# A change to a kernel

A Trainium2 kernel in raw Bass. Each change is traced through the code before it is run; then its result is given, and at the end why.

## The inputs

From the reference program:

~~~python
D_MODEL = 1024
BATCH = 1
SEQ = 512
DEPTH = 2
N_MIXERS = 2
N_NSA_LAYERS = (DEPTH + N_MIXERS - 1) // N_MIXERS
N_DIFF_LAYERS = DEPTH // N_MIXERS
REL_BUCKETS = 32
REL_MAX_DIST = 128
N_BIAS_MAPS = 16
NSA_HEADS = 16
NSA_GROUPS = 4
NSA_HPG = NSA_HEADS // NSA_GROUPS
NSA_HEAD_DIM = D_MODEL // NSA_HEADS
NSA_WIDTH = NSA_HEADS * NSA_HEAD_DIM
NSA_KV = NSA_GROUPS * NSA_HEAD_DIM
CMP_BLOCK = 32
CMP_STRIDE = 16
CMP_HIDDEN = 2 * NSA_HEAD_DIM
SEL_BLOCK = 64
SEL_TOPK = 8
WINDOW = 512
NSA_QBLOCK = 64
NSA_SPLIT_SIZES = [NSA_WIDTH] + [NSA_KV] * 6 + [3 * NSA_HEADS, NSA_WIDTH]
NSA_IN = sum(NSA_SPLIT_SIZES)
DIFF_HEADS = 8
DIFF_HALF = D_MODEL // (2 * DIFF_HEADS)
DIFF_VDIM = 2 * DIFF_HALF
DIFF_WIDTH = DIFF_HEADS * DIFF_VDIM
DIFF_IN = 4 * DIFF_WIDTH
DIFF_QBLOCK = 128
NEG = -1e30
BIG = 1e9
EPS = 1e-6
N_A_LAYERS = DEPTH // 2
N_B_LAYERS = DEPTH - N_A_LAYERS
HEAD_DIM = 64
RWKV_HEADS = D_MODEL // HEAD_DIM
DECAY_LORA = 64
AAA_LORA = 64
GATE_LORA = 160
def setup_inputs(seed=0):
    out = dict(first_inputs(seed))
    for name, value in second_inputs(seed + 1).items():
        if name != "x":
            out[name + "_2"] = value
    return out
def setup_inputs(seed=0):
    import zlib
    import numpy as np
    out = dict(_drawn_inputs(seed))
    spreads = {}
    factors = {'w_decay1_2': 8.0, 'w_decay2_2': 8.0, 'gn_b_2': 5.724, 'sinks_2': 8.0, 'conv_b_2': 5.84}
    for name, (base, spread) in spreads.items():
        noise = np.random.default_rng([zlib.crc32(name.encode()), seed]).standard_normal(out[name].shape)
        drawn = base * np.exp(spread * noise) if base else spread * noise
        out[name] = __import__('jax').numpy.asarray(drawn.astype(out[name].dtype))
    for name, factor in factors.items():
        out[name] = (out[name] * factor).astype(out[name].dtype)
    return out
~~~

## The kernel

This version passes the check below. Parts that the changes do not touch are left out, as marked.

~~~python
from contextlib import ExitStack
import numpy as np
import concourse.bass as bass
from concourse import mybir
ALU = mybir.AluOpType
ACT = mybir.ActivationFunctionType
AX = mybir.AxisListType.X
F32 = mybir.dt.float32
BF16 = mybir.dt.bfloat16
F32R = mybir.dt.float32r
P = 128
T = 512
NT = T // P
D = 1024
KD = D // P
NEG = -1e30
EPS = 1e-6
HEADS, GROUPS, HPG, DH = 16, 4, 4, 64
# ... lines 19 to 21 left out
NCP = 32
CMP_K = CMP_BLOCK * DH // P
# ... lines 24 to 31 left out
BLK = 32
# ... lines 33 to 41 left out
    for part in range(3):
# ... lines 43 to 69 left out
V_SUBLN = 176
V_CONV = 184
N_VEC = V_CONV + 2 * 176
# ... lines 73 to 78 stand in the diff
        words = 52496
        self.arena_base = -(-nc.sbuf_base // 32) * 32
        ctx.enter_context(nc.sbuf_tensor("arena", [P, words], F32))
        self.buffers = 0
        self.words = words
        self.ps = ctx.enter_context(nc.psum_tensor("ps", [P, 8, 512], F32))
        self.at = 0
        self.x = self.take(NT, D)
        self.uT_at = self.at
        self.uT = self.take(KD, T)
# ... lines 89 to 96 stand in the diff
        self.post_g = self.take(D)
        self.stat_at = self.at
        self.stat = self.take(256)
# ... lines 100 to 105 left out
        self.ident = self.const[:, C_IDENT:C_IDENT + P]
        self.proj_ready = self.sem("proj_ready")
        self.proj_taken = self.sem("proj_taken")
        self.groups = 0
        self.raw_arrived = [self.sem(f"raw_arrived{r}") for r in range(self.RAW)]
# ... lines 111 to 113 left out
        self.loads = []
        self.splits = []
        self.hi_issued = self.lo_issued = 0
        self.slots_done = 0
        self.stage_done = self.sem("stage_done")
        self.dve_step = self.sem("dve_step")
        self.act_step = self.sem("act_step")
# ... lines 121 to 126 stand in the diff
        self.next_g_arrived = self.sem("next_g_arrived")
        self.norms = self.uhis = self.repeats = 0
# ... lines 129 to 143 stand in the diff
    def take(self, *shape, at=None):
        n = int(np.prod(shape))
        if at is None:
            at = self.at
            self.at += n + -n % 8
        assert at + n <= self.words, (at + n, self.words)
        self.buffers += 1
        v = self.nc.alloc_sbuf_tensor_at(f"buffer{self.buffers}", [P, n], F32, offset=self.arena_base + 4 * at)[:]
        if len(shape) == 2:
            v = v.rearrange("p (a b) -> p a b", a=shape[0])
        if len(shape) == 3:
            v = v.rearrange("p (a b c) -> p a b c", a=shape[0], b=shape[1])
        return v
    def take_r(self, name, a, b, at=None):
        if at is None:
            at = self.at
            self.at += a * b
        assert at + a * b <= self.words, (at + a * b, self.words)
        return self.nc.alloc_sbuf_tensor_at(name, [P, a, b], F32R, offset=self.arena_base + 4 * at)[:]
# ... lines 163 to 167 left out
    def release(self, ld, sem, value):
        self.loads[ld][4] = (sem, value)
    def release_slot(self, ld):
        self.slots_done += 1
        self.release(ld, self.slot_done, self.slots_done)
    def whole(self, ld):
        k, n = self.loads[ld][1:3]
# ... lines 175 to 181 stand in the diff
        pe.wait_ge(self.hi_ready, self.loads[ld][3] + 1)
    def wait_lo(self, pe, ld):
        pe.wait_ge(self.lo_ready, self.loads[ld][3] + 1)
    def fetch(self, sp, ld):
        src, k, n, _, _ = self.loads[ld]
        if ld >= self.RAW:
            _, _, _, part, release = self.loads[ld - self.RAW]
            if part is None:
                sp.wait_ge(*release)
            else:
                sp.wait_ge(self.lo_ready, part + 1)
        sp.dma_start(self.whole(ld)[0:src.shape[0]], src).then_inc(self.raw_arrived[ld % self.RAW], 16)
    def split_hi(self, act, upto):
        while self.hi_issued < len(self.splits) and self.splits[self.hi_issued] <= upto:
            part = self.hi_issued
# ... lines 197 to 205 stand in the diff
        while self.lo_issued < len(self.splits) and self.splits[self.lo_issued] <= upto:
            part = self.lo_issued
# ... lines 208 to 215 stand in the diff
        g = self.groups
        self.groups += n
        return g
    def warm_up(self):
# ... lines 220 to 229 stand in the diff
        if g >= 4:
            pe.wait_ge(self.proj_taken, g - 3)
class Steps:
    def __init__(self, eng, sem):
        self.eng, self.sem, self.n = eng, sem, 0
    def __call__(self, ins):
        self.n += 1
        ins.then_inc(self.sem, 1)
        self.eng.wait_ge(self.sem, self.n)
def w_cols(w, c0, n):
    return w.rearrange("(k p) m -> p k m", p=P)[:, :, c0:c0 + n]
def project_features(env, pe, ld, rhs, g, cols=P, ready=None):
# ... lines 242 to 249 left out
        nc.tensor.matmul(out, hi[:, k, :], rhs[0][:, k, :], start=(k == 0), stop=False)
        nc.tensor.matmul(out, hi[:, k, :], rhs[1][:, k, :], start=False, stop=False)
    env.wait_lo(pe, ld)
# ... lines 253 to 259 stand in the diff
    width = n // banks
    def out(i, b):
        return env.ps[:, 2 * i + b, :] if banks == 2 else env.ps[:, 4 + i, 0:n]
    def highs(index, i):
        hi = env.parts(lds[index])[0]
        for k in range(m):
            for part in range(2):
                for b in range(banks):
                    nc.tensor.matmul(out(i, b), lhs[part][:, index * m + k, i * P:(i + 1) * P],
                                     hi[:, k, b * width:(b + 1) * width],
                                     start=(index + k == 0 and part == 0), stop=False)
    def lows(index, i):
        lo = env.parts(lds[index])[1]
        for k in range(m):
            for b in range(banks):
                stop = index * m + k == kd - 1
                mm = nc.tensor.matmul(out(i, b), lhs[0][:, index * m + k, i * P:(i + 1) * P],
                                      lo[:, k, b * width:(b + 1) * width], start=False, stop=stop)
                if stop:
# ... lines 279 to 288 stand in the diff
        env.wait_lo(pe, lds[index])
# ... lines 290 to 302 stand in the diff
    for k in range(0, kd, m):
        lds.append(env.load(w_cols(w, c0, n)[:, k:k + m, :]))
        if k + m < kd:
# ... lines 306 to 309 left out
def load_features(env, w, c0, n, cols=P):
    out = []
    for c in range(c0, c0 + n, cols):
        ld = env.load(w_cols(w, c, cols))
# ... lines 314 to 319 left out
        self.env = env
# ... lines 321 to 328 left out
class Setup(Stage):
    def __init__(self, env):
        super().__init__(env)
        self.bias = env.take(HEADS, T, at=env.words - HEADS * T)
# ... lines 333 to 349 left out
        env, io, nc = self.env, self.env.io, self.env.nc
# ... lines 351 to 353 left out
        for part in range(3):
# ... lines 355 to 373 left out
    def tensor(self, pe):
        env, nc = self.env, self.env.nc
# ... lines 376 to 378 left out
        for n in range(6):
            size = [128, 56, 88, 88, 88, 88][n]
            tr = nc.tensor.transpose(env.ps[:, n // 4, (n % 4) * P:(n % 4) * P + size], self.rows[0:size, n, :],
# ... lines 382 to 384 left out
        env, nc = self.env, self.env.nc
# ... lines 386 to 394 left out
        env, nc = self.env, self.env.nc
# ... lines 396 to 404 left out
        for part in range(3):
# ... lines 406 to 415 left out
        env, nc = self.env, self.env.nc
# ... lines 417 to 424 left out
class Renorm:
    def __init__(self, env, g_row, u):
        self.env, self.g_row, self.u = env, g_row, u
        self.rms_n = env.norms - NT * env.repeats
        self.n, self.hi_n, self.g_n = env.norms, env.uhis, env.norms // NT + 1
# ... lines 430 to 432 left out
        self.un = env.big.rearrange("p (t d) -> p t d", t=NT)
        self.ssq, self.rms, self.rstd = env.stat[:, 0:4], env.stat[:, 4:8], env.stat[:, 8:12]
    def fetch(self, pool):
        env = self.env
# ... lines 437 to 453 stand in the diff
        for k in range(KD):
            tr = nc.tensor.transpose(env.ps[:, 2 * i + k // 4, (k % 4) * P:(k % 4 + 1) * P],
                                     self.un[:, i, k * P:(k + 1) * P], env.ident)
        tr.then_inc(env.un_turned, 1)
    def turned(self, i):
        return self.env.ps[:, 2 * i:2 * i + 2, :].rearrange("p b (k t) -> p (b k) t", t=P)
    def high(self, act, i):
        env, nc = self.env, self.env.nc
        act.wait_ge(env.un_turned, self.n + i + 1)
        nc.scalar.activation(self.u[0][:, :, i * P:(i + 1) * P], self.turned(i),
                             ACT.Copy).then_inc(env.uhi_ready if len(self.u) == 2 else env.uT_ready, 1)
    def low(self, dve, i):
        env, nc = self.env, self.env.nc
        if len(self.u) == 2:
            dve.wait_ge(env.uhi_ready, self.hi_n + i + 1)
            nc.vector.tensor_tensor(self.u[1][:, :, i * P:(i + 1) * P], self.turned(i),
                                    self.u[0][:, :, i * P:(i + 1) * P].bitcast(F32),
                                    ALU.subtract).then_inc(env.uT_ready, 1)
    def wait(self, pe):
        pe.wait_ge(self.env.uT_ready, self.n + NT)
class Norm(Stage):
    def __init__(self, env, g_row, u, x_arrived):
        super().__init__(env)
        self.norm, self.x_arrived = Renorm(env, g_row, u), x_arrived
    def gpsimd(self, pool, step):
        self.norm.fetch(pool)
# ... lines 480 to 493 stand in the diff
        for i in range(NT):
            self.norm.turn(pe, i)
        self.norm.wait(pe)
class NormAgain(Stage):
    def __init__(self, env, norm):
        super().__init__(env)
        self.norm = norm
# ... lines 501 to 506 left out
    def tensor(self, pe):
        for i in range(NT):
            self.norm.turn(pe, i)
        self.norm.wait(pe)
class Output(Stage):
    def __init__(self, env, w_out, g_row, oT, o=None, z=None, kd=KD, following=None):
        super().__init__(env)
# ... lines 514 to 616 stand in the diff
        self.m, self.setup = m, setup
        w = env.io["nsa_w_in"][0]
        width = GROUPS * DH
        self.q = load_features(env, w, 0, D)
# ... lines 621 to 630 left out
        env, nc = self.env, self.env.nc
        u = self.m.u
        for ld, g in self.q + self.kvc:
# ... lines 634 to 636 left out
        for keys, (lds, g) in self.branches:
# ... lines 638 to 640 left out
        ld, g = self.gates
        project_tokens(env, pe, [ld], u, g)
        for ld, g in self.z:
# ... lines 644 to 655 left out
    def scalar(self, act, step):
        env, nc, m = self.env, self.env.nc, self.m
        env.split_hi(act, self.q[0][0])
        for j, (ld, g) in enumerate(self.q):
            env.split_hi(act, ld + 1)
            act.wait_ge(env.proj_ready, g + 1)
            nc.scalar.activation(m.qT[:, j, :], env.bank(g), ACT.Copy, scale=DH ** -0.5).then_inc(env.proj_taken, 1)
        for j, (ld, g) in enumerate(self.kvc):
            env.split_hi(act, ld + 1)
            dst = (m.kcT, m.vcT)[j // 2]
            act.wait_ge(env.proj_ready, g + 1)
# ... lines 667 to 672 left out
        for (keys, (lds, g)), (kT, v) in zip(self.branches, ((m.ksT, m.vs), (m.kwT, m.vw))):
# ... lines 674 to 685 left out
        ld, g = self.gates
# ... lines 687 to 691 left out
        for k, (ld, g) in enumerate(self.z):
# ... lines 693 to 696 left out
class NsaCompress(Stage):
# ... lines 698 to 716 left out
    def tensor(self, pe):
        env, nc, m = self.env, self.env.nc, self.m
        pe.wait_ge(m.small_arrived, 16 * 5)
        for kv in range(2):
            tr = nc.tensor.transpose(env.ps[:, 4, kv * CMP_K:(kv + 1) * CMP_K], m.pe_rows[0:CMP_K, kv, :],
# ... lines 722 to 724 left out
        for kv, src in enumerate((m.kcT, m.vcT)):
            for k in range(CMP_K):
# ... lines 727 to 731 left out
                bias = nc.tensor.matmul(env.ps[:, 5, 2 * kv:2 * kv + 2],
# ... lines 733 to 746 left out
    def scalar(self, act, step):
        env, nc, m = self.env, self.env.nc, self.m
        act.wait_ge(self.hid_bias_taken, 1)
        for kv in range(2):
            act.wait_ge(self.hid_ready, kv + 1)
            nc.scalar.activation(m.hid[:, kv, 0:GROUPS * NC], env.ps[:, 6 + kv, 0:GROUPS * NC], ACT.Silu,
                                 bias=m.hid_bias[:, 2 * kv:2 * kv + 1]).then_inc(self.hid_taken, 1)
    def vector(self, dve, step):
        env, nc, m = self.env, self.env.nc, self.m
# ... lines 756 to 776 left out
        env, nc, m = self.env, self.env.nc, self.m
# ... lines 778 to 817 left out
        env, nc, m = self.env, self.env.nc, self.m
# ... lines 819 to 831 left out
        env, nc, m = self.env, self.env.nc, self.m
# ... lines 833 to 835 left out
        def take(i):
            dve.wait_ge(self.bias_ready, i + 1)
            if i >= 2:
                dve.wait_ge(self.p_ready, i - 1)
            nc.vector.tensor_copy(m.sc[:, i % 2, :], env.ps[:, 6, :]).then_inc(self.bias_taken, 1)
            dve.wait_ge(self.bias_taken, i + 1)
            dve.wait_ge(self.s_ready, i + 1)
            for odd in range(2):
                part = m.sc[:, i % 2, :].rearrange("p (h two c) -> p h two c", two=2, c=NCP)[:, :, odd, :]
                add = nc.vector.tensor_tensor(part, env.ps[:, 7 - 5 * odd, 0:256].rearrange("p (h c) -> p h c", c=NCP),
                                              part, ALU.add)
            add.then_inc(self.s_taken, 1)
            dve.wait_ge(self.s_taken, i + 1)
# ... lines 849 to 886 left out
        env, nc, m = self.env, self.env.nc, self.m
# ... lines 888 to 896 left out
        def turn(u):
            i = self.units[u][0]
            pe.wait_ge(self.p_ready, u + 1)
            if u >= 3:
                self.copied(pe, u - 3)
            for kt in range(i + 1):
                tr = nc.tensor.transpose(env.ps[:, 3 + u % 3, kt * P:(kt + 1) * P], m.p[:, u % 4, kt * P:(kt + 1) * P],
                                         env.ident)
            tr.then_inc(self.pT_ready, 1)
# ... lines 906 to 931 left out
        env, nc, m = self.env, self.env.nc, self.m
# ... lines 933 to 963 left out
        env, nc, m = self.env, self.env.nc, self.m
# ... lines 965 to 1004 left out
        def take(*shape):
            nonlocal at
            v = env.take(*shape, at=at)
            at += int(np.prod(shape))
            return v
        self.bias = bias
# ... lines 1011 to 1040 left out
        self.nmax, self.psum, self.scale = small(16), small(16), small(16)
# ... lines 1042 to 1045 left out
    def __init__(self, env, at=None):
        self.env, self.at = env, env.area if at is None else at
# ... lines 1048 to 1054 left out
        take = Area(env)
        self.bias = bias
        self.qT, self.kT, self.v = take(KD, T), take(KD, T), take(NT, D)
        self.u = [env.take_r("diff_u_hi", KD, T, at=env.uT_at), env.take_r("diff_u_lo", KD, T, at=take.at)]
        self.oT = [env.take_r("diff_o_hi", KD, T, at=env.area), env.take_r("diff_o_lo", KD, T, at=env.area + KD * T)]
# ... lines 1060 to 1066 left out
        self.nmax, self.psum, self.scale, self.inv = small(6), small(6), small(6), small(8)
# ... lines 1068 to 1085 left out
        env, u = self.env, self.m.u
        for ld, g in self.qk:
            project_features(env, pe, ld, u, g)
        lds, g = self.v
        project_tokens(env, pe, lds, u, g)
        for ld, g in self.z:
            project_features(env, pe, ld, u, g)
    def scalar(self, act, step):
        env, nc, m = self.env, self.env.nc, self.m
        env.split_hi(act, self.qk[0][0])
        for j, (ld, g) in enumerate(self.qk):
# ... lines 1097 to 1100 left out
        lds, g = self.v
# ... lines 1102 to 1106 left out
        for k, (ld, g) in enumerate(self.z):
# ... lines 1108 to 1136 left out
        env, nc, m = self.env, self.env.nc, self.m
# ... lines 1138 to 1146 left out
        def turn(u):
            i = self.units[u][0]
            pe.wait_ge(self.a_ready, u + 1)
            if u >= 2:
                pe.wait_ge(self.pT_copied, u - 1)
            for kt in range(i + 1):
                tr = nc.tensor.transpose(env.ps[:, 4 + u % 2, kt * P:(kt + 1) * P],
                                         m.p[:, 2 * (u % 3), kt * P:(kt + 1) * P], env.ident)
            tr.then_inc(self.pT_ready, 1)
# ... lines 1156 to 1174 left out
        env, nc, m = self.env, self.env.nc, self.m
# ... lines 1176 to 1195 left out
        env, nc, m = self.env, self.env.nc, self.m
# ... lines 1197 to 1217 left out
        def take(b):
            dve.wait_ge(self.pv_done, 4 * b + 4)
            nc.vector.tensor_tensor(
                m.o[:, self.units[4 * b][0], 512 * (b % 2):512 * (b % 2) + 512].rearrange("p (u d) -> p u d", d=P),
                env.ps[:, 6 + b % 2, :].rearrange("p (u d) -> p u d", d=P),
                m.inv[:, 4 * (b % 2):4 * (b % 2) + 4].unsqueeze(2).to_broadcast([P, 4, P]),
                ALU.mult).then_inc(self.o_taken, 1)
# ... lines 1225 to 1249 left out
        self.ms_ready, self.rstd_ready = env.sem("subln_ms"), env.sem("subln_rstd")
# ... lines 1251 to 1255 left out
        env, nc, m = self.env, self.env.nc, self.m
# ... lines 1257 to 1266 left out
class FfnUp(Stage):
# ... lines 1268 to 1271 left out
        self.lds = []
        self.g0 = env.groups
# ... lines 1274 to 1281 left out
        env, nc = self.env, self.env.nc
        for n, ld in enumerate(self.lds):
# ... lines 1284 to 1289 left out
    def scalar(self, act, step):
        env, nc, m = self.env, self.env.nc, self.m
# ... lines 1292 to 1300 left out
        for j in range(FT):
            for half in range(2):
# ... lines 1303 to 1308 left out
                nc.scalar.activation(m.conv[:, 2 * (j % 2) + half, :], env.bank(g), ACT.Identity,
                                     scale=self.col(2, half, j), bias=self.col(3, half, j)).then_inc(self.scaled, 1)
# ... lines 1311 to 1318 left out
    def vector(self, dve, step):
        env, nc, m = self.env, self.env.nc, self.m
# ... lines 1321 to 1325 left out
        def act_lo(j):
            dve.wait_ge(self.act_hi_ready, j + 1)
            nc.vector.tensor_tensor(m.act[1][:, j, :], m.gelu[:, j % 2, :], m.act[0][:, j, :].bitcast(F32),
                                    ALU.subtract).then_inc(self.act_done, 1)
        for j in range(FT):
            for half in range(2):
# ... lines 1332 to 1336 left out
                nc.vector.scalar_tensor_tensor(c[:, 2:T], env.bank(g)[:, 0:T - 2], self.col(0, half, j), c[:, 2:T],
                                               ALU.mult, ALU.add).then_inc(env.proj_taken, 1)
# ... lines 1339 to 1351 left out
        take = Area(env, env.big_at)
# ... lines 1353 to 1355 left out
        take = Area(env)
# ... lines 1357 to 1362 left out
        self.nmax, self.psum, self.esink, self.scale = take(16), take(16), take(16), take(16)
        self.o = env.big.rearrange("p (t d) -> p t d", t=NT)
class KvProject(Stage):
    def __init__(self, env, m, g_row):
        super().__init__(env)
        self.again = Renorm(env, g_row, m.u)
# ... lines 1369 to 1373 left out
    def tensor(self, pe):
        env = self.env
        for ld, g in self.keys:
            project_features(env, pe, ld, self.m.u, g)
        project_tokens(env, pe, self.values[0], self.m.u, self.values[1], elsewhere=len(self.keys))
    def gpsimd(self, pool, step):
        self.again.fetch(pool)
# ... lines 1381 to 1387 stand in the diff
        for j, (ld, g) in enumerate(self.keys):
            env.split_hi(act, ld + 1)
            act.wait_ge(env.proj_ready, g + 1)
# ... lines 1391 to 1394 left out
            cp.then_inc(env.proj_taken, 1)
        lds, g = self.values
        env.split_hi(act, lds[-1] + 1)
        for i in range(NT):
            act.wait_ge(env.proj_ready, g + i + 1)
            nc.scalar.activation(m.v[:, i, :], env.ps[:, 4 + i, 0:256], ACT.Copy).then_inc(env.proj_taken, 1)
        env.split_hi(act, lds[-1] + 2)
class SwaProject(Stage):
# ... lines 1403 to 1411 left out
        for ld, g in self.q:
            project_features(self.env, pe, ld, self.m.u, g)
    def scalar(self, act, step):
        env, nc = self.env, self.env.nc
        env.split_hi(act, self.q[0][0])
        for j, (ld, g) in enumerate(self.q):
            env.split_hi(act, ld + 1)
            act.wait_ge(env.proj_ready, g + 1)
# ... lines 1420 to 1422 left out
            cp.then_inc(env.proj_taken, 1)
# ... lines 1424 to 1429 left out
class SwaAttend(Attend):
# ... lines 1431 to 1435 left out
    def tensor(self, pe):
        env, nc, m = self.env, self.env.nc, self.m
# ... lines 1438 to 1446 left out
        def turn(u):
            i = self.units[u][0]
            pe.wait_ge(self.p_ready, u + 1)
            if u >= 3:
                pe.wait_ge(self.pT_copied, u - 2)
            for kt in range(1 + (i > 0)):
                tr = nc.tensor.transpose(env.ps[:, 3 + u % 3, kt * P:(kt + 1) * P], m.p[:, u % 3, kt * P:(kt + 1) * P],
                                         env.ident)
            tr.then_inc(self.pT_ready, 1)
# ... lines 1456 to 1473 left out
    def scalar(self, act, step):
        env, nc, m = self.env, self.env.nc, self.m
        n_units = len(self.units)
        def exp(u):
# ... lines 1478 to 1483 left out
            nc.scalar.activation(m.p[:, u % 3, 0:n], m.s[:, u % 3, 0:n], ACT.Exp, scale=-1.0,
                                 bias=m.nmax[:, u % 16:u % 16 + 1],
                                 accum_out=m.psum[:, u % 16:u % 16 + 1]).then_inc(self.p_ready, 1)
# ... lines 1487 to 1494 left out
    def vector(self, dve, step):
        env, nc, m = self.env, self.env.nc, self.m
        n_units = len(self.units)
        band = env.const[:, C_BAND:C_BAND + 2 * P]
        def bias(u):
# ... lines 1500 to 1513 left out
        def combine(b):
            at, h0 = 8 * (b % 2), 8 * (b % 2)
            dve.wait_ge(self.s_biased, 8 * b + 8)
            nc.vector.tensor_tensor(m.esink[:, at:at + 8], m.nmax[:, at:at + 8], m.sinks[:, h0:h0 + 8],
                                    ALU.add).then_inc(self.esum_ready, 1)
# ... lines 1519 to 1533 left out
class RwkvMemory:
    def __init__(self, env):
# ... lines 1536 to 1545 stand in the diff
        self.sg = take(2, T)
        self.mixes = [[env.take_r("mix0_hi", KD, T, at=env.big_at), env.take_r("mix0_lo", KD, T, at=slot(4))],
                      [env.take_r("mix1_hi", KD, T, at=slot(2)), env.take_r("mix1_lo", KD, T, at=slot(3))]]
        self.oT = [env.take_r("rwkv_o_hi", KD, T, at=env.uT_at), env.take_r("rwkv_o_lo", KD, T, at=slot(2))]
        self.z = self.decay
        core = Area(env, env.uT_at)
        self.ring = []
        for _ in range(2):
            ring = {"ab": core(4, P), "ak": core(4, P), "rs": core(8, P), "tok": core(2, 2, P)}
# ... lines 1555 to 1564 left out
        take = Area(env, env.stat_at + 64)
# ... lines 1566 to 1579 left out
class RwkvProject(Stage):
# ... lines 1581 to 1599 left out
    def vector(self, dve, step):
        env, nc, m = self.env, self.env.nc, self.m
        step(nc.vector.tensor_scalar(m.xx[:, :, 0:1], env.uT[:, :, 0:1], -1.0, None, ALU.mult))
        def low(n, k):
            dve.wait_ge(self.mix_hi_ready, KD * n + k + 1)
            nc.vector.tensor_tensor(m.mixes[n % 2][1][:, k, :], env.pair_tmp[:, k % 2, :],
                                    m.mixes[n % 2][0][:, k, :].bitcast(F32), ALU.subtract).then_inc(self.mix_ready, 1)
# ... lines 1607 to 1622 left out
        env, nc, m = self.env, self.env.nc, self.m
        for n, lds in enumerate(([self.w1], self.k, [self.a1], self.r, self.g1)):
# ... lines 1625 to 1630 left out
        for (ld, g), hid in zip(self.second, (m.tanh_w, m.hid_a)):
# ... lines 1632 to 1636 left out
    def scalar(self, act, step):
        env, nc, m = self.env, self.env.nc, self.m
        def high(n, k):
            if n >= 2 and k == 0:
                act.wait_ge(env.proj_ready, self.last[n - 2] + 1)
            act.wait_ge(self.mixed, KD * n + k + 1)
            nc.scalar.activation(m.mixes[n % 2][0][:, k, :], env.pair_tmp[:, k % 2, :],
                                 ACT.Copy).then_inc(self.mix_hi_ready, 1)
        def take(entry, dst, func, rows=P):
            ld, g = entry
            env.split_hi(act, ld + 1)
            act.wait_ge(env.proj_ready, g + 1)
            nc.scalar.activation(dst, env.bank(g)[0:rows, :], func).then_inc(env.proj_taken, 1)
# ... lines 1650 to 1670 left out
        lds, g = self.v
# ... lines 1672 to 1677 left out
        for (ld, g), dst, col in zip(self.second, (m.decay, m.a), (V_B, V_B + 8)):
            for k in range(KD):
                act.wait_ge(env.proj_ready, g + k + 1)
                nc.scalar.activation(dst[:, k, :], env.bank(g + k), ACT.Sigmoid,
                                     bias=env.vec[:, col + k:col + k + 1]).then_inc(env.proj_taken, 1)
# ... lines 1683 to 1694 left out
        env, nc, m = self.env, self.env.nc, self.m
# ... lines 1696 to 1714 left out
        env, nc, m = self.env, self.env.nc, self.m
# ... lines 1716 to 1731 left out
        env, nc, m = self.env, self.env.nc, self.m
# ... lines 1733 to 1759 left out
        env, nc, m = self.env, self.env.nc, self.m
# ... lines 1761 to 1789 left out
        env, nc, m = self.env, self.env.nc, self.m
        c = DECAY_SCALE
        step(nc.scalar.activation(m.coef, m.mid, ACT.Exp, scale=-c))
        nc.scalar.activation(m.epos, m.mid, ACT.Exp, scale=c).then_inc(self.cols_ready, 1)
# ... lines 1794 to 1801 left out
        env, nc, m = self.env, self.env.nc, self.m
# ... lines 1803 to 1817 left out
class RwkvCore(Stage):
    QUADS = [(c, pr) for c in range(NT) for pr in range(KD // 2)]
    HALF = len(QUADS) // 2
# ... lines 1821 to 1835 left out
        first = ("ab", "ak", "T", "G2", "Z")
# ... lines 1837 to 1848 left out
        for index, key in enumerate(self.order):
# ... lines 1850 to 1873 left out
        env, nc, m = self.env, self.env.nc, self.m
        mmul = nc.tensor.matmul
        for index, (name, n) in enumerate(self.order):
# ... lines 1877 to 1970 left out
        m, ps = self.m, self.banks(("dg", n))
# ... lines 1972 to 1979 left out
        env, nc, m = self.env, self.env.nc, self.m
# ... lines 1981 to 2033 left out
        env, nc, m = self.env, self.env.nc, self.m
# ... lines 2035 to 2083 left out
        for ring in self.m.ring:
# ... lines 2085 to 2130 left out
        self.lds = [env.load(g2[0:P].unsqueeze(1), split=False), env.load(g2[P:160].unsqueeze(1), split=False)]
        self.g0 = env.group(KD)
        for ld in self.lds:
# ... lines 2134 to 2139 left out
        env, nc, m = self.env, self.env.nc, self.m
        def turn(i):
            if i >= 2:
                pe.wait_ge(self.y_copied, i - 1)
            for k in range(KD):
                tr = nc.tensor.transpose(env.ps[:, 4 + 2 * (i % 2) + k // 4, (k % 4) * P:(k % 4 + 1) * P],
                                         m.kk[:, k, i * P:(i + 1) * P], env.ident)
            tr.then_inc(self.y_turned, 1)
        turn(0)
        turn(1)
        for ld in self.lds:
# ... lines 2151 to 2161 left out
        env, nc, m = self.env, self.env.nc, self.m
# ... lines 2163 to 2175 left out
        env, nc, m = self.env, self.env.nc, self.m
# ... lines 2177 to 2314 left out
~~~

## The check

Each version is built for the chip and then run in the instruction-level simulator with its race detector on. The run must end, and the outputs must be finite and agree with the reference within bounds. A version can fail by a data race, a semaphore race, a deadlock, NaN or inf, wrong values, a read of memory that it has not written, or a refusal by the build. The simulator fills memory that was never written with NaN and refuses most reads of bytes that still belong to an earlier tile. The race detector takes semaphore waits and drains, with what follows from them, as order. Queue order serves between TensorE's matmuls and transposes, except in the row-tile case below; on another engine it does not order a compute instruction's write after an earlier compute instruction's read, whatever the distance. It also counts as data races, when nothing orders them, two engines on one PSUM bank and 32-partition quadrant, reads included; two matmuls from different row tiles of one tiling mode into one bank and quadrant; and two Pool instructions in which different Q7 cores both read or both write the same 16 partitions, the cores being counted from each operand's start partition. A wait on an engine's compute instruction covers its earlier compute instructions. Most reads of SBUF or PSUM bytes last written under another tensor's name are refused, padding included.

## Change 1, to the kernel above

~~~diff
--- before.py
+++ after.py
@@ -73,6 +73,7 @@
 WARM_UP = 16
 class Env:
     RAW = 3
+    PARTS = 3
     SLOT = 1024
     def __init__(self, nc, ctx, io):
         self.nc, self.ctx, self.io = nc, ctx, io
@@ -89,8 +90,8 @@
         self.big_at = self.at
         self.big = self.take(NT * D)
         self.raw = self.take(self.RAW, self.SLOT)
-        self.part_hi = self.take_r("weights_hi", 2, self.SLOT)
-        self.part_lo = self.take_r("weights_lo", 2, self.SLOT)
+        self.part_hi = self.take_r("weights_hi", self.PARTS, self.SLOT)
+        self.part_lo = self.take_r("weights_lo", self.PARTS, self.SLOT)
         self.const = self.take(N_CONST)
         self.vec = self.take(N_VEC)
         self.post_g_at = self.at
@@ -121,6 +122,7 @@
         self.pool_step = self.sem("pool_step")
         self.rms_ready = self.sem("rms_ready")
         self.un_ready = self.sem("un_ready")
+        self.rstd_ready = self.sem("rstd_ready")
         self.un_turned = self.sem("un_turned")
         self.uhi_ready = self.sem("uhi_ready")
         self.uT_ready = self.sem("uT_ready")
@@ -129,15 +131,14 @@
         self.next_g = self.pair_tmp.rearrange("p a b -> p (a b)")
         self.eps, self.sqrt_junk = self.stat[:, 12:13], self.stat[:, 13:14]
         self.tr_ready = self.sem("tr_ready")
-        self.oT_ready = self.sem("oT_ready")
+        self.oT_even_ready, self.oT_odd_ready = self.sem("oT_even_ready"), self.sem("oT_odd_ready")
         self.otmp_ready, self.oT_hi_ready = self.sem("otmp_ready"), self.sem("oT_hi_ready")
         self.yrms_ready = self.sem("yrms_ready")
         self.g_arrived = self.sem("g_arrived")
         self.outs = 0
         self.trs = 0
-        self.ots = 0
+        self.ots = self.otmps = 0
         self.stored = self.sem("stored")
-        self.x_edge_added = self.sem("x_edge_added")
         self.x_added = self.sem("x_added")
     def sem(self, name):
         return self.ctx.enter_context(self.nc.semaphore(name))
@@ -175,7 +176,7 @@
         return self.raw[:, ld % self.RAW, 0:k * n].rearrange("p (k n) -> p k n", k=k)
     def parts(self, ld):
         k, n, part = self.loads[ld][1:4]
-        return [ring[:, part % 2, 0:k * n].rearrange("p (k n) -> p k n", k=k) for ring in (self.part_hi, self.part_lo)]
+        return [ring[:, part % self.PARTS, 0:k * n].rearrange("p (k n) -> p k n", k=k) for ring in (self.part_hi, self.part_lo)]
     def wait_whole(self, eng, ld):
         eng.wait_ge(self.raw_arrived[ld % self.RAW], 16 * (ld // self.RAW + 1))
     def wait_hi(self, pe, ld):
@@ -197,9 +198,9 @@
             ld = self.splits[part]
             n = self.loads[ld][1] * self.loads[ld][2]
             self.wait_whole(act, ld)
-            if part >= 2:
-                act.wait_ge(*self.loads[self.splits[part - 2]][4])
-            self.nc.scalar.activation(self.part_hi[:, part % 2, 0:n], self.raw[:, ld % self.RAW, 0:n],
+            if part >= self.PARTS:
+                act.wait_ge(*self.loads[self.splits[part - self.PARTS]][4])
+            self.nc.scalar.activation(self.part_hi[:, part % self.PARTS, 0:n], self.raw[:, ld % self.RAW, 0:n],
                                       ACT.Copy).then_inc(self.hi_ready, 1)
             self.hi_issued += 1
     def split_lo(self, pool, upto):
@@ -208,8 +209,8 @@
             ld = self.splits[part]
             n = self.loads[ld][1] * self.loads[ld][2]
             pool.wait_ge(self.hi_ready, part + 1)
-            self.nc.gpsimd.tensor_tensor(self.part_lo[:, part % 2, 0:n], self.raw[:, ld % self.RAW, 0:n],
-                                         self.part_hi[:, part % 2, 0:n].bitcast(F32),
+            self.nc.gpsimd.tensor_tensor(self.part_lo[:, part % self.PARTS, 0:n], self.raw[:, ld % self.RAW, 0:n],
+                                         self.part_hi[:, part % self.PARTS, 0:n].bitcast(F32),
                                          ALU.subtract).then_inc(self.lo_ready, 1)
             self.lo_issued += 1
     def group(self, n=1):
@@ -220,10 +221,7 @@
         for _ in range(WARM_UP):
             self.nc.tensor.matmul(self.ps[:, 7, :], self.hot[:, 0:P], self.hot[:, 0:512], start=True, stop=True)
     def wait_x(self, eng, n, i):
-        if i in (0, NT - 1):
-            eng.wait_ge(self.x_edge_added, 2 * n + 1 + (i > 0))
-        else:
-            eng.wait_ge(self.x_added, (NT - 2) * n + i)
+        eng.wait_ge(self.x_added, NT * n + i + 1)
     def bank(self, g):
         return self.ps[:, g % 4, :]
     def wait_bank(self, pe, g):
@@ -253,7 +251,7 @@
     for k in range(KD):
         mm = nc.tensor.matmul(out, lo[:, k, :], rhs[0][:, k, :], start=False, stop=(k == KD - 1))
     mm.then_inc(env.proj_ready, 1)
-def project_tokens(env, pe, lds, lhs, g, kd=KD, elsewhere=0):
+def project_tokens(env, pe, lds, lhs, g, kd=KD, elsewhere=0, turns=None, ending=None):
     nc = env.nc
     m, n = env.loads[lds[0]][1:3]
     banks = -(-n // 512)
@@ -279,10 +277,31 @@
                     mm.then_inc(env.proj_ready, 1)
         if i == NT - 1 and index < len(lds) - 1:
             mm.then_inc(env.slot_done, 1)
+    def both(index, i):
+        env.wait_lo(pe, lds[index])
+        highs(index, i)
+        lows(index, i)
     if g > elsewhere:
         pe.wait_ge(env.proj_taken, g - elsewhere)
-    apart = len(lds) - 2 if banks == 2 else len(lds)
-    for index in range(apart):
+    first, apart = 0, len(lds) - env.PARTS if banks == 2 else len(lds)
+    if turns:
+        first = 3
+        turns.turn(pe, 0)
+        turns.turn(pe, 1)
+        k = 2
+        for index, i in ((0, 0), (0, 1), (0, 2), (1, 0), (1, 1), (1, 2), (2, 0),
+                         (0, 3), (1, 3), (2, 1), (2, 2), (2, 3)):
+            if i == 0:
+                turns.wait_turned(pe, index)
+            if (index, i) == (0, 3):
+                turns.wait_banks(pe)
+            both(index, i)
+            if k < KD:
+                turns.turn(pe, k)
+                k += 1
+    for index in range(first, apart):
+        if turns:
+            turns.wait_turned(pe, index)
         env.wait_hi(pe, lds[index])
         for i in range(NT):
             highs(index, i)
@@ -290,13 +309,13 @@
         for i in range(NT):
             lows(index, i)
     if apart < len(lds):
-        a, b = apart, apart + 1
-        env.wait_lo(pe, lds[a])
-        for index, i in ((a, 0), (a, 1), (a, 2), (b, 0), (a, 3), (b, 1), (b, 2), (b, 3)):
-            if (index, i) == (b, 0):
-                env.wait_lo(pe, lds[b])
-            highs(index, i)
-            lows(index, i)
+        a, b, c = range(apart, len(lds))
+        if turns:
+            turns.wait_turned(pe, c)
+        for index, i in ((a, 0), (b, 0), (a, 1), (c, 0), (b, 1), (c, 1), (a, 2), (b, 2), (c, 2), (a, 3), (b, 3), (c, 3)):
+            both(index, i)
+            if ending and (index, i) == (b, 3):
+                ending()
 def load_tokens(env, w, c0, n, kd=KD):
     m = env.SLOT // n
     lds = []
@@ -437,17 +456,26 @@
         pool.dma_start(env.next_g, self.g_row.partition_broadcast(P)).then_inc(env.next_g_arrived, 16)
     def square(self, act, step, i):
         env, nc = self.env, self.env.nc
-        step(nc.scalar.activation(self.un[:, i, :], env.x[:, i, :], ACT.Square, accum_out=self.ssq[:, i:i + 1]))
+        step(nc.scalar.activation(env.uT[:, :, i * P:(i + 1) * P], env.x[:, i, :].rearrange("p (k t) -> p k t", t=P),
+                                  ACT.Square, accum_out=self.ssq[:, i:i + 1]))
         nc.scalar.activation(self.rms[:, i:i + 1], self.ssq[:, i:i + 1], ACT.Sqrt, scale=1.0 / D,
                              bias=env.eps).then_inc(env.rms_ready, 1)
-    def scale(self, dve, step, i, again=False):
+    def scale(self, dve, i):
         env, nc = self.env, self.env.nc
-        if not again:
-            dve.wait_ge(env.rms_ready, self.rms_n + i + 1)
-            step(nc.vector.reciprocal(self.rstd[:, i:i + 1], self.rms[:, i:i + 1]))
         dve.wait_ge(env.next_g_arrived, 16 * self.g_n)
         nc.vector.scalar_tensor_tensor(self.un[:, i, :], env.x[:, i, :], self.rstd[:, i:i + 1], env.next_g,
                                        ALU.mult, ALU.mult).then_inc(env.un_ready, 1)
+    def gain(self, dve, i):
+        env, nc = self.env, self.env.nc
+        dve.wait_ge(env.next_g_arrived, 16 * self.g_n)
+        nc.vector.tensor_tensor(self.un[:, i, :], env.x[:, i, :], env.next_g, ALU.mult)
+    def invert(self, dve, i):
+        dve.wait_ge(self.env.rms_ready, self.rms_n + i + 1)
+        self.env.nc.vector.reciprocal(self.rstd[:, i:i + 1], self.rms[:, i:i + 1]).then_inc(self.env.rstd_ready, 1)
+    def unit(self, act, i):
+        act.wait_ge(self.env.rstd_ready, self.rms_n + i + 1)
+        self.env.nc.scalar.activation(self.un[:, i, :], self.un[:, i, :], ACT.Copy,
+                                      scale=self.rstd[:, i:i + 1]).then_inc(self.env.un_ready, 1)
     def turn(self, pe, i):
         env, nc = self.env, self.env.nc
         pe.wait_ge(env.un_ready, self.n + i + 1)
@@ -480,14 +508,18 @@
         self.env.split_lo(pool, 1)
     def scalar(self, act, step):
         act.wait_ge(self.x_arrived, 16)
+        self.norm.square(act, step, 0)
         for i in range(NT):
-            self.norm.square(act, step, i)
+            if i + 1 < NT:
+                self.norm.square(act, step, i + 1)
+            self.norm.unit(act, i)
         self.env.split_hi(act, 1)
         for i in range(NT):
             self.norm.high(act, i)
     def vector(self, dve, step):
         for i in range(NT):
-            self.norm.scale(dve, step, i)
+            self.norm.gain(dve, i)
+            self.norm.invert(dve, i)
         for i in range(NT):
             self.norm.low(dve, i)
     def tensor(self, pe):
@@ -514,103 +546,149 @@
         self.o, self.oT, self.kd, self.g_row, self.z = o, oT, kd, g_row, z
         self.n = env.outs
         env.outs += 1
-        self.ot0, self.tr0 = env.ots, env.trs
+        self.ot0, self.tmp0 = env.ots, env.otmps
         if o is not None:
             env.ots += KD
-            env.trs += KD
+        if z is not None:
+            env.otmps += KD
         self.lds, self.g0 = load_tokens(env, w_out, 0, D, kd)
         self.y = env.big.rearrange("p (t d) -> p t d", t=NT)
         self.ssq, self.rms, self.rstd = env.stat[:, 16:20], env.stat[:, 20:24], env.stat[:, 24:28]
         self.tmp = env.pair_tmp
         self.norm = Renorm(env, *following) if following else None
+    def wait_turned(self, eng, k):
+        eng.wait_ge((self.env.oT_even_ready, self.env.oT_odd_ready)[k % 2], self.ot0 // 2 + k // 2 + 1)
+    def wait_banks(self, pe):
+        if self.z is not None:
+            pe.wait_ge(self.env.otmp_ready, self.tmp0 + KD)
+        else:
+            self.wait_turned(pe, KD - 2)
+            self.wait_turned(pe, KD - 1)
+    def turn(self, pe, k):
+        env, nc = self.env, self.env.nc
+        if k >= 2:
+            if self.z is not None:
+                pe.wait_ge(env.otmp_ready, self.tmp0 + k - 1)
+            else:
+                self.wait_turned(pe, k - 2)
+        for t in range(NT):
+            tr = nc.tensor.transpose(env.ps[:, 6 + k % 2, t * P:(t + 1) * P],
+                                     self.o[:, t, k * P:(k + 1) * P], env.ident)
+        tr.then_inc(env.tr_ready, 1)
+    def turned(self, k):
+        return self.tmp[:, k % 2, :] if self.z is not None else self.env.ps[:, 6 + k % 2, :]
     def tensor(self, pe):
-        env, nc = self.env, self.env.nc
-        if self.o is not None:
-            for k in range(KD):
-                if k >= 2:
-                    pe.wait_ge(env.otmp_ready, self.ot0 + k - 1)
-                for t in range(NT):
-                    tr = nc.tensor.transpose(env.ps[:, 6 + k % 2, t * P:(t + 1) * P],
-                                             self.o[:, t, k * P:(k + 1) * P], env.ident)
-                tr.then_inc(env.tr_ready, 1)
-            pe.wait_ge(env.oT_ready, self.ot0 + KD)
-        project_tokens(env, pe, self.lds, self.oT, self.g0, self.kd)
+        env = self.env
+        turns = self if self.o is not None else None
+        ending = (lambda: self.norm.turn(pe, 0)) if self.norm else None
+        project_tokens(env, pe, self.lds, self.oT, self.g0, self.kd, turns=turns, ending=ending)
         if self.norm:
-            for i in range(NT):
+            for i in range(1, NT):
                 self.norm.turn(pe, i)
             self.norm.wait(pe)
     def scalar(self, act, step):
         env, nc = self.env, self.env.nc
         env.split_hi(act, self.lds[0])
         for k in range(KD if self.o is not None else 0):
-            act.wait_ge(env.otmp_ready, self.ot0 + k + 1)
-            nc.scalar.activation(self.oT[0][:, k, :], self.tmp[:, k % 2, :], ACT.Copy).then_inc(env.oT_hi_ready, 1)
+            if self.z is not None:
+                act.wait_ge(env.otmp_ready, self.tmp0 + k + 1)
+            else:
+                act.wait_ge(env.tr_ready, self.ot0 + k + 1)
+            nc.scalar.activation(self.oT[0][:, k, :], self.turned(k), ACT.Copy).then_inc(env.oT_hi_ready, 1)
+            if k in (1, 3):
+                env.split_hi(act, self.lds[(k + 1) // 2])
         env.split_hi(act, self.lds[-1])
         nc.scalar.activation(env.sqrt_junk, env.eps, ACT.Sqrt)
-        for i in range(NT + 3):
-            if i < NT:
-                act.wait_ge(env.proj_ready, self.g0 + 2 * i + 2)
-                step(nc.scalar.activation(self.y[:, i, :].rearrange("p (b n) -> p b n", b=2),
-                                          env.ps[:, 2 * i:2 * i + 2, :], ACT.Square,
-                                          accum_out=self.ssq[:, i:i + 1]))
-                nc.scalar.activation(self.rms[:, i:i + 1], self.ssq[:, i:i + 1], ACT.Sqrt, scale=1.0 / D,
-                                     bias=env.eps).then_inc(env.yrms_ready, 1)
-            if self.norm and 1 <= i <= NT:
-                env.wait_x(act, self.n, i - 1)
-                self.norm.square(act, step, i - 1)
-            if self.norm and i >= 3:
-                self.norm.high(act, i - 3)
-                env.split_hi(act, self.lds[-1] + min(i - 2, 2))
+        def square(i):
+            act.wait_ge(env.proj_ready, self.g0 + 2 * i + 2)
+            step(nc.scalar.activation(self.y[:, i, :].rearrange("p (b n) -> p b n", b=2),
+                                      env.ps[:, 2 * i:2 * i + 2, :], ACT.Square,
+                                      accum_out=self.ssq[:, i:i + 1]))
+            nc.scalar.activation(self.rms[:, i:i + 1], self.ssq[:, i:i + 1], ACT.Sqrt, scale=1.0 / D,
+                                 bias=env.eps).then_inc(env.yrms_ready, 1)
+        def square_x(i):
+            env.wait_x(act, self.n, i)
+            self.norm.square(act, step, i)
+        square(0)
+        square(1)
+        if self.norm:
+            square_x(0)
+            self.norm.unit(act, 0)
+        square(2)
+        if self.norm:
+            square_x(1)
+            self.norm.high(act, 0)
+            self.norm.unit(act, 1)
+        square(3)
+        if self.norm:
+            square_x(2)
+            self.norm.high(act, 1)
+            self.norm.unit(act, 2)
+            square_x(3)
+            env.split_hi(act, self.lds[-1] + 1)
+            self.norm.high(act, 2)
+            self.norm.unit(act, 3)
+            env.split_hi(act, self.lds[-1] + 2)
+            self.norm.high(act, 3)
     def gpsimd(self, pool, step):
         env = self.env
         pool.dma_start(env.post_g, self.g_row.partition_broadcast(P)).then_inc(env.g_arrived, 16)
+        if self.o is not None and self.z is not None:
+            env.split_lo(pool, self.lds[0])
+            for k in range(1, KD, 2):
+                pool.wait_ge(env.oT_hi_ready, self.ot0 + k + 1)
+                env.nc.gpsimd.tensor_tensor(self.oT[1][:, k, :], self.tmp[:, k % 2, :], self.oT[0][:, k, :].bitcast(F32),
+                                            ALU.subtract).then_inc(env.oT_odd_ready, 1)
+                if k <= 3:
+                    env.split_lo(pool, self.lds[(k + 1) // 2])
         if self.norm:
             env.split_lo(pool, self.lds[0])
             if self.o is not None:
-                pool.wait_ge(env.oT_ready, self.ot0 + KD)
+                self.wait_turned(pool, KD - 2)
+                self.wait_turned(pool, KD - 1)
             self.norm.fetch(pool)
-        env.split_lo(pool, self.lds[-1])
-        for i in range(1, NT - 1):
-            pool.wait_ge(env.proj_taken, self.g0 + 2 * i + 2)
-            env.nc.gpsimd.tensor_tensor(env.x[:, i, :], env.x[:, i, :], self.y[:, i, :],
-                                        ALU.add).then_inc(env.x_added, 1)
-        env.split_lo(pool, self.lds[-1] + 2)
+        env.split_lo(pool, self.lds[-1] + 2 if self.norm else self.lds[-1])
     def vector(self, dve, step):
         env, nc = self.env, self.env.nc
         for k in range(KD if self.o is not None else 0):
-            tr, tmp = env.ps[:, 6 + k % 2, :], self.tmp[:, k % 2, :]
-            dve.wait_ge(env.tr_ready, self.tr0 + k + 1)
-            if k >= 2:
-                dve.wait_ge(env.oT_ready, self.ot0 + k - 1)
+            tr = env.ps[:, 6 + k % 2, :]
             if self.z is not None:
-                nc.vector.tensor_tensor(tmp, tr, self.z[:, k, :], ALU.mult).then_inc(env.otmp_ready, 1)
+                dve.wait_ge(env.tr_ready, self.ot0 + k + 1)
+                if k >= 2:
+                    self.wait_turned(dve, k - 2)
+                nc.vector.tensor_tensor(self.tmp[:, k % 2, :], tr, self.z[:, k, :], ALU.mult).then_inc(env.otmp_ready, 1)
+                if k % 2:
+                    self.low(dve, k - 1)
             else:
-                nc.vector.tensor_copy(tmp, tr).then_inc(env.otmp_ready, 1)
-            if k:
-                self.low(dve, k - 1)
-        if self.o is not None:
-            self.low(dve, KD - 1)
+                self.low(dve, k)
         dve.wait_ge(env.g_arrived, 16 * (self.n + 1))
-        for i in range(NT + 3):
-            if i < NT:
-                dve.wait_ge(env.yrms_ready, NT * self.n + i + 1)
-                step(nc.vector.reciprocal(self.rstd[:, i:i + 1], self.rms[:, i:i + 1]))
-                y = self.y[:, i, :]
-                nc.vector.scalar_tensor_tensor(y, env.ps[:, 2 * i:2 * i + 2, :].rearrange("p b n -> p (b n)"),
-                                               self.rstd[:, i:i + 1], env.post_g, ALU.mult,
-                                               ALU.mult).then_inc(env.proj_taken, 2)
-            if i in (0, NT - 1):
-                dve.wait_ge(env.proj_taken, self.g0 + 2 * i + 2)
-                nc.vector.tensor_tensor(env.x[:, i, :], env.x[:, i, :], y, ALU.add).then_inc(env.x_edge_added, 1)
-            if self.norm and 1 <= i <= NT:
-                self.norm.scale(dve, step, i - 1)
-            if self.norm and i >= 3:
-                self.norm.low(dve, i - 3)
+        def add(i):
+            dve.wait_ge(env.yrms_ready, NT * self.n + i + 1)
+            step(nc.vector.reciprocal(self.rstd[:, i:i + 1], self.rms[:, i:i + 1]))
+            step(nc.vector.scalar_tensor_tensor(self.y[:, i, :], env.ps[:, 2 * i:2 * i + 2, :].rearrange("p b n -> p (b n)"),
+                                                self.rstd[:, i:i + 1], env.post_g, ALU.mult, ALU.mult))
+            nc.vector.tensor_tensor(env.x[:, i, :], env.x[:, i, :], self.y[:, i, :], ALU.add).then_inc(env.x_added, 1)
+        add(0)
+        if self.norm:
+            dve.wait_ge(env.x_added, NT * self.n + 1)
+            self.norm.gain(dve, 0)
+        for i in range(1, NT):
+            add(i)
+            if self.norm:
+                self.norm.invert(dve, i - 1)
+                dve.wait_ge(env.x_added, NT * self.n + i + 1)
+                self.norm.gain(dve, i)
+                if i >= 2:
+                    self.norm.low(dve, i - 2)
+        if self.norm:
+            self.norm.invert(dve, NT - 1)
+            self.norm.low(dve, NT - 2)
+            self.norm.low(dve, NT - 1)
     def low(self, dve, k):
         env = self.env
         dve.wait_ge(env.oT_hi_ready, self.ot0 + k + 1)
-        env.nc.vector.tensor_tensor(self.oT[1][:, k, :], self.tmp[:, k % 2, :], self.oT[0][:, k, :].bitcast(F32),
-                                    ALU.subtract).then_inc(env.oT_ready, 1)
+        env.nc.vector.tensor_tensor(self.oT[1][:, k, :], self.turned(k), self.oT[0][:, k, :].bitcast(F32),
+                                    ALU.subtract).then_inc((env.oT_even_ready, env.oT_odd_ready)[k % 2], 1)
 class NsaProject(Stage):
     def __init__(self, env, m, setup):
         super().__init__(env)
@@ -1381,7 +1459,7 @@
         self.env.split_lo(pool, self.values[0][-1] + 2)
     def vector(self, dve, step):
         for i in range(NT):
-            self.again.scale(dve, step, i, again=True)
+            self.again.scale(dve, i)
     def scalar(self, act, step):
         env, nc, m = self.env, self.env.nc, self.m
         env.split_hi(act, self.keys[0][0])
@@ -1536,10 +1614,10 @@
         slot = lambda n: env.area + n * KD * T
         take = Area(env)
         self.r, self.k, self.a = take(KD, T), take(KD, T), take(KD, T)
-        both = take(2, 2 * KD * T)
-        self.rhs = both[:, :, 0:KD * T].rearrange("p a (k t) -> p a k t", k=KD)
+        both = take(3, KD * T)
+        self.rhs = both[:, 0:3:2, :].rearrange("p a (k t) -> p a k t", k=KD)
         self.decay, self.kk = self.rhs[:, 0], self.rhs[:, 1]
-        self.v = both[:, 0, KD * T:2 * KD * T].rearrange("p (t d) -> p t d", t=NT)
+        self.v = both[:, 1, :].rearrange("p (t d) -> p t d", t=NT)
         take.at = slot(6)
         self.xx = self.kk
         self.tanh_w, self.hid_a = take(T), take(T)
~~~

### Trace

1. The diff, in order.
- `Env`: `PARTS = 3`. `part_hi`/`part_lo` grow from 2 to 3 slots of 1024 words, and the index becomes `part % self.PARTS`.
- Semaphores: `rstd_ready`, `oT_even_ready` and `oT_odd_ready` are new. `oT_ready` and `x_edge_added` go. `otmps` is a new counter.
- `split_hi`/`split_lo`: slot reuse distance 3. `wait_x`: one count, `NT * n + i + 1`.
- `project_tokens`: interleaved `turns`, the last three loads interleaved, an `ending` callback.
- `Renorm`: the `square` junk goes to `env.uT`; `scale` splits into `gain`, `invert` and `unit`.
- `Norm`: ACT does square/unit, DVE does gain/invert.
- `Output`: turns in banks 6/7, odd lows on Pool when `z` is given, x adds all on DVE.
- `KvProject`: new `scale` signature. `RwkvMemory`: `both` is 3 slots.

2. Ring of 3. Can a part be overwritten early? Part p waits for the release of p-3, and it uses slot p % 3, which p-3 used. For 8 token loads, `apart` is 5, so (a, b, c) = (5, 6, 7). Load 7's part needs load 4 released, and load 4 is finished before (a,0). Releases come at (0,3), (1,3), (2,3), 3, 4, (5,3), (6,3), in load order. The ring is sound.

3. Space. The two rings add 2048 words. `both` shrinks from 4 slots to 3; decay, v and kk stay at slots 3, 4 and 5. `both[:, 0:3:2, :]` picks slots 3 and 5, as before. `N_CONST` and several takes are left out, so no total can be formed.

4. Turns in `project_tokens`. Turns 0 and 1 go first. Turns 2, 3, 4 follow (0,0), (0,1), (0,2), and turns 5, 6, 7 follow (1,0), (1,1), (1,2). Tile 3 uses banks 6/7. Its first use, (0,3), stands behind `wait_banks`. With `z`, that waits `otmp_ready` for 8 products, the only bank readers. Without `z`, it waits for both last lows, which also follow ACT's reads. The banks are safe.

5. Is index 6 (even) waited for? `wait_turned` names 0, 1, 2, 3, 4 and 7, so the even semaphore is asked only for three of its four lows on PE in the `z` case. `highs` reads `oT[1][:, 6]`, written by DVE `low(6)`. Pool, however, runs `self.wait_turned(pool, KD - 2)` before splitting loads 3 and up when a norm follows, and PE waits `wait_lo` on load 6. That chain orders it.

6. Without `z`, Pool waits for turn 7 after splitting only load 0's low part, while PE needs load 1's low part at (1,0), before turns 5 to 7. Is this a cycle? Only if the preceding stage did not split ahead. `KvProject` and `Output` split two loads ahead; the end of `SwaProject` is left out. Not established.

7. `Output` tail. PE's `ending` stands before (c,3) and waits for `un_ready` of tile 0. That needs `unit(0)`, which needs `invert(0)` after `add(1)`, hence tiles 0 and 1 only; (c,1) is already issued. No cycle. The transposes go to banks 0/1, which `add(0)` has read. `square_x(0)` writes columns 0:128 of `env.uT`, perhaps under `rwkv_o_hi`; PE's reads of those columns ended with tile 0, and ACT has waited `proj_ready` for it. Clean.

8. `un` and `y` both view `env.big`. `gain(i)` overwrites y[i] after `dve.wait_ge(env.x_added, NT * self.n + i + 1)`, which covers both the read of y and the write of x. `unit(i)` waits for `rstd_ready`, incremented by `invert(i)`, which stands after `gain(i)` on DVE, so it also covers the gain's write.

9. `Norm.vector`. Which wait left with the old code? Old `scale` began with `dve.wait_ge(env.rms_ready, self.rms_n + i + 1)`. `rms_ready` came from ACT's `square`, after `act.wait_ge(self.x_arrived, 16)`. So the read of `env.x` on DVE was ordered after the load of x through ACT.
Now the first trip is `gain(dve, 0)`: `dve.wait_ge(env.next_g_arrived, 16 * self.g_n)`, then `nc.vector.tensor_tensor(self.un[:, i, :], env.x[:, i, :], env.next_g, ALU.mult)`. The `rms_ready` wait sits in `invert`, after this read.

10. Does `next_g_arrived` imply that x is there? It is raised by Pool's `pool.dma_start(env.next_g, ...)` in `fetch`, whose body shows no wait on x, and `Norm.gpsimd` calls it first. The x load counts on `x_arrived`. The Trainium skill's DMA page says nothing orders DMAs across the 16 engines, and only the full completion count shows that a DMA's data has landed. So one transfer's completion does not by itself show the other's.

11. Could an earlier DVE wait cover it? The x semaphore is handed to `Norm`, and the only printed wait on it is ACT's, inside this stage. Parts of `Setup` and of the stage frame are left out, but no printed line orders DVE after it. For i = 1, `invert(0)` has waited for `rms_ready`, so the tile 1 to 3 reads are ordered. Tile 0's read alone is exposed. In `Output`, the matching `gain(0)` waits for `x_added`, so the fault is confined to the first norm.

12. Remaining: `KvProject.again.scale(dve, i)` matches its new signature, and rstd columns 8:12 are kept. `env.ots` and the old `trs` grew together, so `tr_ready` counts agree.

13. Weighing: step 9 is an unordered DMA write of x against DVE's read of tile 0, met at the very start and independent of values. If the simulator's timing puts the load late, the same read could appear as unwritten memory, but the missing order is the defect. The step 6 deadlock rests on unseen lines and would come much later. A data race on `env.x` is forecast.

Verdict before the run: it fails with a data race (chance of passing: 14 in 100).

### Result

The version deadlocked.

~~~text
DeadlockException: Deadlock detected!
simulate(): machine quiescent with 20 timeline(s) still parked — deadlock:
  core 0 I-14316: parked on SemWait { wait: SyncWait { sync_type: semaphore, id: 100, ant_name: Some("proj_ready"), wait_mode: sem_ge_imm, wait_value: Some(45), wait_reg: None }, receive_overhead_ns: 8 }
  core 0 I-17985: parked on SemWait { wait: SyncWait { sync_type: semaphore, id: 178, ant_name: Some("lambda_exps"), wait_mode: sem_ge_imm, wait_value: Some(1), wait_reg: None }, receive_overhead_ns: 7 }
  core 0 I-20916: parked on SemWait { wait: SyncWait { sync_type: semaphore, id: 105, ant_name: Some("weights_hi_ready"), wait_mode: sem_ge_imm, wait_value: Some(40), wait_reg: None }, receive_overhead_ns: 35 }
[cut]
~~~

## Trying a fix

A wait for `proj_ready` 45, one for `weights_hi_ready` 40 and one for `lambda_exps` 1 are parked; the rest is cut. The old `Output.vector` ended each tile's product with `.then_inc(env.proj_taken, 2)`. The new `add(i)` wraps it in `step(...)`, so eight groups per `Output` are never counted as taken. 45 is likely group 44, the first after the first `Output`, whose `g0` is then 36. `wait_bank` asks `proj_taken` for 44 - 3 = 41, but 36 is all that was counted, so PE stops and `proj_ready` stays at 44. The other two waits fit engines held behind it. A repair can restore the count at the product, which is the last read of the projected groups, and make the add wait for it. Separately, no printed line orders step 9's read of `env.x` in `Norm.vector` after the load, so DVE also gets the `x_arrived` wait.

~~~diff
--- before.py
+++ after.py
@@ -518,4 +518,5 @@
             self.norm.high(act, i)
     def vector(self, dve, step):
+        dve.wait_ge(self.x_arrived, 16)
         for i in range(NT):
             self.norm.gain(dve, i)
@@ -666,6 +667,8 @@
             dve.wait_ge(env.yrms_ready, NT * self.n + i + 1)
             step(nc.vector.reciprocal(self.rstd[:, i:i + 1], self.rms[:, i:i + 1]))
-            step(nc.vector.scalar_tensor_tensor(self.y[:, i, :], env.ps[:, 2 * i:2 * i + 2, :].rearrange("p b n -> p (b n)"),
-                                                self.rstd[:, i:i + 1], env.post_g, ALU.mult, ALU.mult))
+            nc.vector.scalar_tensor_tensor(self.y[:, i, :], env.ps[:, 2 * i:2 * i + 2, :].rearrange("p b n -> p (b n)"),
+                                           self.rstd[:, i:i + 1], env.post_g, ALU.mult,
+                                           ALU.mult).then_inc(env.proj_taken, 2)
+            dve.wait_ge(env.proj_taken, self.g0 + 2 * i + 2)
             nc.vector.tensor_tensor(env.x[:, i, :], env.x[:, i, :], self.y[:, i, :], ALU.add).then_inc(env.x_added, 1)
         add(0)
~~~

Each `Output` again adds 4 * 2 = 8 to `proj_taken`, as many as its groups, so the wait for 41 passes at 42. The add still waits for its own product, and no space is used. The `x_arrived` wait asks DVE for what ACT already awaits. The main risk is a later hidden fault: step 6's possible cycle for an `Output` without `z`, or an order missing in the rearranged turns. A pass is somewhat more likely than not. Chance of passing: 72 in 100.

The patched version passed the check.

The pass confirms that restoring `.then_inc(env.proj_taken, 2)` ends the deadlock; the patched version was not run on a chip. That hunk cures the fault, and its wait takes the place of the `step` wait, so nothing that the change set out to do is given up. The group numbers 36 and 44 rest partly on left-out lines; the lost increments and the wait for `g - 3` are printed. The `x_arrived` wait in `Norm.vector` was never tested alone; in this kernel, whose semaphores are only incremented and waited for with `wait_ge`, an added wait cannot end the deadlock. Neither its need nor a race on `env.x` is proven. It may repeat an order that left-out lines give.

## Why change 1 failed

The deciding rule comes from the code: later stages wait for absolute, cumulative counts of `proj_taken`, through `pe.wait_ge(env.proj_taken, g - 3)` or `g - elsewhere` for tokens, so a stage that takes groups must also report them. Before the change, the count on the scaling instruction did this, and the same semaphore ordered y before the add on DVE and Pool.

A chip would hang too (not run), since an unsatisfiable semaphore wait is a hang cause named in the Trainium skill's "Debugging Trainium Hangs".

The trace in hindsight. No step visited the lost increment. Step 1 lists the x adds moving to DVE but not the removed `ALU.mult).then_inc(env.proj_taken, 2)`. Step 7 accepts banks 0/1 as free because `add(0)` has read them, without asking who reports the banks to later stages. Step 12 recounts `tr_ready` but not `proj_taken`. Reading `add(i)` beside the printed `wait_bank` line would have shown the shortfall before any run.

Steps 9 to 11 turned an order not visible in the printed lines into the forecast. The run ended in a deadlock instead, and the patched version passed with an `x_arrived` wait added. The deadlock left open in step 6 concerned Pool's `wait_turned` before the low parts. Those lines also stand in the patched version, so it was not this deadlock.

To carry over. When a rewrite removes an instruction's `then_inc` or turns it to another semaphore, as a `step` helper does, list every wait on the old semaphore, in later stages too, and recount its cumulative total against the group numbers.
